# Rework of the opening RMS statistics of x: per-token column sums, root on a [P, 4] tile, spread through PSUM bank 5

A Trainium2 kernel in raw Bass, reviewed for correctness before it was run.

## The reference

~~~python
import jax, jax.numpy as jnp
from jax import lax
import numpy as np
D_MODEL = 2048
BATCH = 1
SEQ = 512
DEPTH = 2
GRID_W = 64
CTX_LEN = 256
HEAD_DIM = 128
N_Q_HEADS = 12
N_KV_HEADS = 4
GQA_GROUP = N_Q_HEADS // N_KV_HEADS
WINDOW = 128
BLOCK = WINDOW
ATTN_WIDTH = N_Q_HEADS * HEAD_DIM
KV_WIDTH = N_KV_HEADS * HEAD_DIM
FOURIER_WIDTH = D_MODEL - ATTN_WIDTH
FOURIER_GROUPS = 4
FOURIER_GROUP_DIM = FOURIER_WIDTH // FOURIER_GROUPS
MIX0_WIDTH = ATTN_WIDTH + FOURIER_WIDTH
SPLIT0 = (ATTN_WIDTH, ATTN_WIDTH + KV_WIDTH, ATTN_WIDTH + 2 * KV_WIDTH,
          ATTN_WIDTH + 2 * KV_WIDTH + FOURIER_WIDTH)
IN0_WIDTH = ATTN_WIDTH + 2 * KV_WIDTH + FOURIER_WIDTH + MIX0_WIDTH
POOL_WINDOWS = (2, 4, 8, 16)
POOL_GROUPS = len(POOL_WINDOWS)
POOL_WIDTH = D_MODEL
POOL_GROUP_DIM = POOL_WIDTH // POOL_GROUPS
IN1_WIDTH = 2 * POOL_WIDTH
ROPE_BASE = 10000.0
ROPE_PAIRS_PER_AXIS = HEAD_DIM // 4
RMS_EPS = 1e-6
kernel_name = "hybrid_swa_fourier_pool_prefix_dit"
def rmsnorm(x, g):
    xf = x.astype(jnp.float32)
    y = xf * lax.rsqrt(jnp.mean(xf * xf, axis=-1, keepdims=True) + RMS_EPS)
    return (y * g.astype(jnp.float32)).astype(x.dtype)
def adaln(cond, w_mod, b_mod):
    m = jax.nn.silu(cond) @ w_mod + b_mod
    return jnp.split(m, 3, axis=-1)
def axial_rope(rows):
    row = jnp.repeat(jnp.arange(rows, dtype=jnp.float32), GRID_W)
    col = jnp.tile(jnp.arange(GRID_W, dtype=jnp.float32), rows)
    inv = 1.0 / (ROPE_BASE ** (jnp.arange(ROPE_PAIRS_PER_AXIS, dtype=jnp.float32) / ROPE_PAIRS_PER_AXIS))
    ang = jnp.stack([row[:, None] * inv, col[:, None] * inv], axis=1)
    return jnp.cos(ang), jnp.sin(ang)
def apply_rope(x, cos, sin):
    B, S, H, _ = x.shape
    xr = x.reshape(B, S, H, 2, 2, ROPE_PAIRS_PER_AXIS).astype(jnp.float32)
    x1, x2 = xr[..., 0, :], xr[..., 1, :]
    cs, sn = cos[None, :, None], sin[None, :, None]
    out = jnp.stack([x1 * cs - x2 * sn, x2 * cs + x1 * sn], axis=-2)
    return out.reshape(B, S, H, HEAD_DIM).astype(x.dtype)
def sink_logits(sink, lead_shape):
    s = sink.astype(jnp.float32).reshape(1, N_KV_HEADS, GQA_GROUP, 1, 1)
    return jnp.broadcast_to(s, lead_shape + (1,))
def windowed_attention(q, k, v, k_ctx, v_ctx, sink):
    B, S = q.shape[:2]
    C = k_ctx.shape[1]
    nblk = S // BLOCK
    scale = HEAD_DIM ** -0.5
    pad = ((0, 0), (WINDOW, WINDOW), (0, 0), (0, 0))
    kp = jnp.pad(k, pad)
    vp = jnp.pad(v, pad)
    qb = q.reshape(B, nblk, BLOCK, N_KV_HEADS, GQA_GROUP, HEAD_DIM).transpose(1, 0, 2, 3, 4, 5)
    def attend_block(args):
        n, qn = args
        kw = lax.dynamic_slice_in_dim(kp, n * BLOCK, BLOCK + 2 * WINDOW, axis=1)
        vw = lax.dynamic_slice_in_dim(vp, n * BLOCK, BLOCK + 2 * WINDOW, axis=1)
        s_win = jnp.einsum('bqkgd,bjkd->bkgqj', qn, kw).astype(jnp.float32) * scale
        s_ctx = jnp.einsum('bqkgd,bjkd->bkgqj', qn, k_ctx).astype(jnp.float32) * scale
        kpos = n * BLOCK - WINDOW + jnp.arange(BLOCK + 2 * WINDOW)
        qpos = n * BLOCK + jnp.arange(BLOCK)
        valid = (jnp.abs(kpos[None, :] - qpos[:, None]) <= WINDOW) & (kpos >= 0)[None, :] & (kpos < S)[None, :]
        s_win = jnp.where(valid, s_win, -jnp.inf)
        logits = jnp.concatenate([sink_logits(sink, s_win.shape[:-1]), s_ctx, s_win], axis=-1)
        p = jax.nn.softmax(logits, axis=-1)
        p_ctx = p[..., 1:1 + C].astype(v.dtype)
        p_win = p[..., 1 + C:].astype(v.dtype)
        return (jnp.einsum('bkgqj,bjkd->bqkgd', p_ctx, v_ctx)
                + jnp.einsum('bkgqj,bjkd->bqkgd', p_win, vw))
    out = lax.map(attend_block, (jnp.arange(nblk), qb))
    return out.transpose(1, 0, 2, 3, 4, 5).reshape(B, S, ATTN_WIDTH)
def context_attention(q, k, v, sink):
    B, C = q.shape[:2]
    qg = q.reshape(B, C, N_KV_HEADS, GQA_GROUP, HEAD_DIM)
    s = jnp.einsum('bqkgd,bjkd->bkgqj', qg, k).astype(jnp.float32) * (HEAD_DIM ** -0.5)
    logits = jnp.concatenate([sink_logits(sink, s.shape[:-1]), s], axis=-1)
    p = jax.nn.softmax(logits, axis=-1)[..., 1:].astype(v.dtype)
    return jnp.einsum('bkgqj,bjkd->bqkgd', p, v).reshape(B, C, ATTN_WIDTH)
def fourier_mix(f, w_f):
    B, N, _ = f.shape
    fg = f.reshape(B, N, FOURIER_GROUPS, FOURIER_GROUP_DIM).astype(jnp.float32)
    z = jnp.fft.fft2(fg, axes=(1, 3), norm="ortho").real.astype(f.dtype)
    return jnp.einsum('bngc,gcd->bngd', z, w_f).reshape(B, N, FOURIER_WIDTH)
def multiscale_pool(u, w_grp, layer_scale):
    B, N, _ = u.shape
    ug = u.reshape(B, N, POOL_GROUPS, POOL_GROUP_DIM)
    cs = jnp.concatenate([jnp.zeros((B, 1, POOL_GROUPS, POOL_GROUP_DIM), jnp.float32),
                          jnp.cumsum(ug.astype(jnp.float32), axis=1)], axis=1)
    t = jnp.arange(N)[:, None]
    w = jnp.array(POOL_WINDOWS, dtype=jnp.int32)[None, :]
    lo = jnp.clip(t - w // 2, 0, N)
    hi = jnp.clip(t - w // 2 + w, 0, N)
    gidx = jnp.arange(POOL_GROUPS)[None, :]
    win_sum = cs[:, hi, gidx, :] - cs[:, lo, gidx, :]
    mean = win_sum / (hi - lo).astype(jnp.float32)[None, :, :, None]
    pooled = (mean - ug.astype(jnp.float32)).astype(u.dtype)
    y = jnp.einsum('bngc,gcd->bngd', pooled, w_grp).reshape(B, N, POOL_WIDTH)
    return y * layer_scale
def attn_fourier_layer(x, ctx, c, c_ctx, cos, sin, norm_g, w_mod, b_mod, w_in, sink, w_f, w_out, need_ctx_out):
    B, S, _ = x.shape
    C = ctx.shape[1]
    shift, scale, gate = adaln(c, w_mod, b_mod)
    shift_c, scale_c, gate_c = adaln(c_ctx, w_mod, b_mod)
    h = rmsnorm(x, norm_g) * (1.0 + scale[:, None]) + shift[:, None]
    hc = rmsnorm(ctx, norm_g) * (1.0 + scale_c) + shift_c
    q, k, v, f, z = jnp.split(h @ w_in, SPLIT0, axis=-1)
    q = apply_rope(q.reshape(B, S, N_Q_HEADS, HEAD_DIM), cos, sin)
    k = apply_rope(k.reshape(B, S, N_KV_HEADS, HEAD_DIM), cos, sin)
    v = v.reshape(B, S, N_KV_HEADS, HEAD_DIM)
    if need_ctx_out:
        qc, kc, vc, fc, zc = jnp.split(hc @ w_in, SPLIT0, axis=-1)
    else:
        kc, vc = jnp.split(hc @ w_in[:, ATTN_WIDTH:ATTN_WIDTH + 2 * KV_WIDTH], 2, axis=-1)
    kc = kc.reshape(B, C, N_KV_HEADS, HEAD_DIM)
    vc = vc.reshape(B, C, N_KV_HEADS, HEAD_DIM)
    y = jnp.concatenate([windowed_attention(q, k, v, kc, vc, sink), fourier_mix(f, w_f)], axis=-1)
    x = x + gate[:, None] * ((y * jax.nn.silu(z)) @ w_out)
    if need_ctx_out:
        qc = qc.reshape(B, C, N_Q_HEADS, HEAD_DIM)
        yc = jnp.concatenate([context_attention(qc, kc, vc, sink), fourier_mix(fc, w_f)], axis=-1)
        ctx = ctx + gate_c * ((yc * jax.nn.silu(zc)) @ w_out)
    return x, ctx
def pool_branch(h, w_in, w_grp, layer_scale, w_out):
    u, z = jnp.split(h @ w_in, 2, axis=-1)
    return (multiscale_pool(u, w_grp, layer_scale) * jax.nn.silu(z)) @ w_out
def pool_layer(x, ctx, c, c_ctx, norm_g, w_mod, b_mod, w_in, w_grp, layer_scale, w_out, need_ctx_out):
    shift, scale, gate = adaln(c, w_mod, b_mod)
    h = rmsnorm(x, norm_g) * (1.0 + scale[:, None]) + shift[:, None]
    x = x + gate[:, None] * pool_branch(h, w_in, w_grp, layer_scale, w_out)
    if need_ctx_out:
        shift_c, scale_c, gate_c = adaln(c_ctx, w_mod, b_mod)
        hc = rmsnorm(ctx, norm_g) * (1.0 + scale_c) + shift_c
        ctx = ctx + gate_c * pool_branch(hc, w_in, w_grp, layer_scale, w_out)
    return x, ctx
def setup_inputs(seed: int = 0) -> dict:
    key = jax.random.key(seed)
    ks = jax.random.split(key, 20)
    D = D_MODEL
    nrm = jax.random.normal
    f32 = jnp.float32
    return {
        "x": nrm(ks[0], (BATCH, SEQ, D), f32),
        "c": nrm(ks[1], (BATCH, D), f32),
        "ctx": nrm(ks[2], (BATCH, CTX_LEN, D), f32),
        "c_ctx": nrm(ks[3], (D,), f32),
        "l0_norm": 1.0 + 0.1 * nrm(ks[4], (D,), f32),
        "l0_w_mod": nrm(ks[5], (D, 3 * D), f32) * (0.5 * D ** -0.5),
        "l0_b_mod": 0.02 * nrm(ks[6], (3 * D,), f32),
        "l0_w_in": nrm(ks[7], (D, IN0_WIDTH), f32) * D ** -0.5,
        "l0_sink": nrm(ks[8], (N_Q_HEADS,), f32),
        "l0_w_f": nrm(ks[9], (FOURIER_GROUPS, FOURIER_GROUP_DIM, FOURIER_GROUP_DIM), f32) * FOURIER_GROUP_DIM ** -0.5,
        "l0_w_out": nrm(ks[10], (MIX0_WIDTH, D), f32) * MIX0_WIDTH ** -0.5,
        "l1_norm": 1.0 + 0.1 * nrm(ks[11], (D,), f32),
        "l1_w_mod": nrm(ks[12], (D, 3 * D), f32) * (0.5 * D ** -0.5),
        "l1_b_mod": 0.02 * nrm(ks[13], (3 * D,), f32),
        "l1_w_in": nrm(ks[14], (D, IN1_WIDTH), f32) * D ** -0.5,
        "l1_w_grp": nrm(ks[15], (POOL_GROUPS, POOL_GROUP_DIM, POOL_GROUP_DIM), f32) * POOL_GROUP_DIM ** -0.5,
        "l1_scale": 1.0 + 0.1 * nrm(ks[16], (POOL_WIDTH,), f32),
        "l1_w_out": nrm(ks[17], (POOL_WIDTH, D), f32) * POOL_WIDTH ** -0.5,
        "final_norm": 1.0 + 0.1 * nrm(ks[18], (D,), f32),
    }
def reference(x, c, ctx, c_ctx,
              l0_norm, l0_w_mod, l0_b_mod, l0_w_in, l0_sink, l0_w_f, l0_w_out,
              l1_norm, l1_w_mod, l1_b_mod, l1_w_in, l1_w_grp, l1_scale, l1_w_out,
              final_norm):
    ROWS = x.shape[1] // GRID_W
    cos, sin = axial_rope(ROWS)
    layer_params = [
        (l0_norm, l0_w_mod, l0_b_mod, l0_w_in, l0_sink, l0_w_f, l0_w_out),
        (l1_norm, l1_w_mod, l1_b_mod, l1_w_in, l1_w_grp, l1_scale, l1_w_out),
    ]
    for i in range(DEPTH):
        need_ctx_out = any(j % 2 == 0 for j in range(i + 1, DEPTH))
        if i % 2 == 0:
            x, ctx = attn_fourier_layer(x, ctx, c, c_ctx, cos, sin, *layer_params[i], need_ctx_out)
        else:
            x, ctx = pool_layer(x, ctx, c, c_ctx, *layer_params[i], need_ctx_out)
    return rmsnorm(x, final_norm)
_drawn_inputs = setup_inputs
def setup_inputs(seed=0):
    import zlib
    import numpy as np
    out = dict(_drawn_inputs(seed))
    spreads = {}
    factors = {'ctx': 4.68,
     'l0_norm': 4.558,
     'l0_b_mod': 7.149,
     'l0_sink': 8.0,
     'l1_b_mod': 4.23,
     'l1_scale': 15.145,
     'l1_norm': 3.361}
    for name, (base, spread) in spreads.items():
        noise = np.random.default_rng([zlib.crc32(name.encode()), seed]).standard_normal(out[name].shape)
        drawn = base * np.exp(spread * noise) if base else spread * noise
        out[name] = __import__('jax').numpy.asarray(drawn.astype(out[name].dtype))
    for name, factor in factors.items():
        out[name] = (out[name] * factor).astype(out[name].dtype)
    return out
~~~

## The kernel before

This version passed the check below.

Parts that the change does not touch are left out, as marked.

~~~python
from contextlib import ExitStack
import numpy as np
import concourse.bass as bass
from concourse import mybir
P = 128
D = 2048
SEQ = 512
CTX = 256
KT = D // P
GROUP = 4
QUADRANT = P // 4
COLS = GROUP * P
HALVES = KT // 2
HEADS, KV_HEADS = 12, 4
GQA = HEADS // KV_HEADS
BLOCKS = SEQ // P
CTX_TILES = CTX // P
STEPS = BLOCKS * GQA
FG = 4
POOL_WINDOWS = (16, 8, 4, 2)
PAD = 8
WIDE = SEQ + 2 * PAD
SCALE = float(P) ** -0.5
EPS = 1e-6
MASKED = -1.0e30
RAW_SLOTS = 4
# ... lines 27 to 29 left out
PAIRS = KT // 2
BATCHES = PAIRS * GROUP
BATCH_SLOTS = 4
RAW_LANDINGS = len(range(0, BATCHES, BATCH_SLOTS))
assert RAW_LANDINGS == len(range(1, BATCHES, BATCH_SLOTS))
B_K, B_V, B_F, B_Q, B_Z, B_O, B_U, B_Z1, B_O1 = starts(1, 1, 1, 3, 4, 4, 4, 4)
LOWER, UPPER = (0, 1, 2, 3), (4, 5, 6, 7)
BANKS = ([LOWER, (6, 7, 4, 5), (2, 3, 0, 1), UPPER, LOWER, UPPER] + [LOWER] * 4 + [UPPER, LOWER] * 8)
POOL_BANKS = (UPPER, LOWER, UPPER, LOWER)
M_O, M_U, M_LATE_U, M_O1, M_END = starts(7, 4, 1, 2, 2)[1:]
M_SCALE, M_SHIFT = 2 * GROUP, 3 * GROUP
EARLY_JOBS = [(2,) * 7 + (0,), (2,) * 7 + (0,), (2,) + (1,) * 7, (2,) + (1,) * 7, (2, 2) + (1,) * 6]
# ... lines 42 to 44 left out
RENORMED_PAIRS = {(2, 1): 0, (3, 0): 1, (3, 1): 2}
EARLY = KT - GROUP
SQ_X, SQ_C, SQ_0, SQ_1 = starts(KT, PAIRS, KT)
SUM_0, SUM_1, SUM_END = starts(2 + KT, 2 + KT - GROUP)
PIECES, PIECES_BEFORE = 8, 3
V_C, V_BM0, V_BMB, V_G0, V_G1, V_GF, V_LS, V_SINK, V_END = starts(
    2 * KT, 4 * KT, 4 * KT, KT, KT, KT, KT, HEADS)
ALU = mybir.AluOpType
ACT = mybir.ActivationFunctionType
AX = mybir.AxisListType
# ... lines 55 to 57 left out
class Chain:
    def __init__(self, eng, sem):
        self.eng, self.sem, self.base, self.n = eng, sem, 0, 0
    def link(self, ins):
        self.n += 1
        ins.then_inc(self.sem, 1)
# ... lines 64 to 75 left out
UNIT_SLOTS = (2, 4, 6, 7, 9, 10, 13)
QUERY_SLOTS = (2, 5, 8)
TILE_SLOTS = (2, 4, 6, 7, 9, 11)
BANK_STEPS = (3, 2, 2, 2, 3, 2, 2, 3, 2, 2, 3, 2, 2, 2)
assert sum(BANK_STEPS) == GROUP * HALVES
BLOCK_SLOTS = (4, 7, 10, 13)
GAINED_TILES = 3 * GROUP
LATE_BANKS = [(0, 0, 6), (0, 1, 7), (1, 0, 0), (1, 1, 1), (2, 0, 2), (3, 0, 3), (2, 1, 4), (3, 1, 5)]
HALVED = HALVES - 3
OUTPUTS_BESIDE = (0, 2, 5, 6)
TURNED_EARLY = 1
MIXER_SLOT, FFT_SLOT = 5, 1
# ... lines 88 to 95 left out
KEY_STEPS = opening_steps(3, (2, 1, 1, 0, 0, 1, 1, 1, 1) + (0, 2) * 10, 0, GROUP * HALVES)
CONTEXT_STEPS = opening_steps(7, (4, 0, 0, 0, 2) + (0, 2) * 10, 0, GROUP * HALVES)
SUM_X_STEP, SUM_C_STEP = 1, 5
AWAKE_STEP, AWAKE_PRODUCTS = 3, 5
CONTEXT_SLOTS = 4
BY_TILES = 2
SPLIT_ORDER = [(p, v) for p in range(PAIRS) for v in range(2)]
def split_at(p, v):
    return 2 * SPLIT_ORDER.index((p, v))
MASK_TILES = 3 + CTX_TILES + 1
HALF = SEQ // 2
QUARTER = HALF // 2
COSINE_TILES = 3
FT_COLS = (QUARTER + 1, QUARTER + 1, QUARTER, QUARTER, QUARTER - 1)
FT_TILES = len(FT_COLS)
*FT_FROM, TURN_COLS = starts(*FT_COLS)
_, C_ODD, S_ODD, S_EVEN, _ = starts(QUARTER + 1, QUARTER, QUARTER, QUARTER - 1)
FT_INTO = (0, 0, C_ODD, S_ODD, S_EVEN)
def build(nc, mod0, weights, modb, cond_in, xT, ctxT, vectors, wf, final_in, ident_in, masks_in, rope_in, dft_tok_in,
          dft_ch_in, edges_in, outT):
    with ExitStack() as whole:
        def sb(name, shape, dt, scope=whole):
            return scope.enter_context(nc.sbuf_tensor(name, shape, dt))
        def sem(name):
            return whole.enter_context(nc.semaphore(name))
# ... lines 121 to 196 left out
        ps = whole.enter_context(nc.psum_tensor("ps", [P, 8, 512], F32))
        ps_flat = ps[:].rearrange("p b n -> p (b n)")
        ROW_BANKS, TOK_BANK, ROOT_BANK = (6, 7), 4, 5
# ... lines 200 to 215 left out
        S_END = 6 * 512 - 256
# ... lines 217 to 219 left out
        first_key_landed, key_landed = sem("first_key_landed"), sem("key_landed")
        x_landed = [sem(f"x_landed{i}") for i in range(4)]
        res_landed = sem("res_landed")
        ctx_landed, vec_landed, rope_landed = sem("ctx_landed"), sem("vec_landed"), sem("rope_landed")
        fft_landed, attn_landed, stored = sem("fft_landed"), sem("attn_landed"), sem("stored")
        ones_ready, own = sem("ones_ready"), sem("own")
        cond_tanh, cond_ready = sem("cond_tanh"), sem("cond_ready")
        mod_used, mod0_ready, tokens_summed = sem("mod_used"), sem("mod0_ready"), sem("tokens_summed")
        sinks_ready, sink_placed, masking_begun = sem("sinks_ready"), sem("sink_placed"), sem("masking_begun")
        acc_step, modv_ready = sem("acc_step"), sem("modv_ready")
        cond_row_landed, cond_row_tanh = sem("cond_row_landed"), sem("cond_row_tanh")
        cond_row_ready = sem("cond_row_ready")
        squared, sq_summed, sq_added = sem("squared"), sem("sq_summed"), sem("sq_added")
        ctx_added, ctx_root_ready = sem("ctx_added"), sem("ctx_root_ready")
        ctx_root_spread, ctx_eye_landed = sem("ctx_root_spread"), sem("ctx_eye_landed")
        ssum_hi_ready, ssum_lo_ready = sem("ssum_hi_ready"), sem("ssum_lo_ready")
        ssum_done, var_ready, rstd_ready = sem("ssum_done"), sem("var_ready"), sem("rstd_ready")
        hi_ready, lo_ready, weights_used = sem("hi_ready"), sem("lo_ready"), sem("weights_used")
        tile_ready, split_hi, split_done = sem("tile_ready"), sem("split_hi"), sem("split_done")
        bank_done, bank_free = sem("bank_done"), sem("bank_free")
        cbank_done, cbank_free = sem("cbank_done"), sem("cbank_free")
        roped = sem("roped")
        mixer_done, mixer_ready = sem("mixer_done"), sem("mixer_ready")
        ft_done, ft_ready, fft_done, fft_free = sem("ft_done"), sem("ft_ready"), sem("fft_done"), sem("fft_free")
        fold_ready, odd_ready = sem("fold_ready"), sem("odd_ready")
        swapped, swap_begun, piece_hi, piece_ready = sem("swapped"), sem("swap_begun"), sem("piece_hi"), sem("piece_ready")
        scores_done, negmax_ready = sem("scores_done"), sem("negmax_ready")
        exp_done, probs_ready, turned = sem("exp_done"), sem("probs_ready"), sem("turned")
        pt_hi_ready, pt_ready, pv_done, y_done = sem("pt_hi_ready"), sem("pt_ready"), sem("pv_done"), sem("y_done")
        tanh_done = sem("tanh_done")
        ubuf_free = sem("ubuf_free")
# ... lines 251 to 264 left out
        def _(sp):
            def load(src, slot):
                sp.dma_start(raw[:, slot].rearrange("p a n -> p (a n)"), src).then_inc(raw_landed[slot], 16)
            def load_batch(k):
                for r in range(2):
                    slot = 2 * (k % BATCH_SLOTS) + r
                    landed = raw_landed[slot] if slot < RAW_SLOTS else batch_landed[slot - RAW_SLOTS]
                    sp.dma_start(mod_units[slot].rearrange("p a n -> p (a n)"), mod0[2 * k + r]).then_inc(landed, 16)
            for q in range(4):
                sp.dma_start(main[:, 4 * q:4 * q + 4].rearrange("p t n -> p (t n)"), xT[q]).then_inc(x_landed[q], 16)
            for k in range(BATCHES):
                if k >= BATCH_SLOTS:
                    sp.wait_ge(mod_used, k + 1 - BATCH_SLOTS)
                load_batch(k)
                if k % GROUP == GROUP - 1 and k < BY_TILES * GROUP:
                    u = k // GROUP
                    if u:
                        sp.wait_ge(lo_ready, u)
                    sp.dma_start(key_raw.rearrange("p a n -> p (a n)"), weights[u]).then_inc(first_key_landed, 16)
                if k == GROUP - 1:
                    sp.dma_start(ctx_t.rearrange("p t n -> p (t n)"), ctxT).then_inc(ctx_landed, 16)
                    sp.dma_start(ctx_eye, ident_in).then_inc(ctx_eye_landed, 16)
            for j in range(RAW_SLOTS):
                sp.wait_ge(mod_used, BATCHES - 3 + j // 2)
                load(weights[HALVES + j], j)
            with sp.Fori(1, (G_END - 1) * HALVES // RAW_SLOTS) as q:
                for j in range(RAW_SLOTS):
                    sp.wait_ge(lo_ready, q * RAW_SLOTS + (HALVES + j + 1 - RAW_SLOTS))
                    load(weights[q * RAW_SLOTS + (HALVES + j)], j)
            for t in range(0, KT, 2):
                sp.wait_ge(out_ready, t + 2)
                sp.dma_start(outT[0, t // 2], finals[:, t:t + 2].rearrange("p t n -> p (t n)")).then_inc(stored, 16)
            for j, (g, b, _) in enumerate(LATE_BANKS):
                if j % 2 == 0:
                    sp.wait_ge(late_scaled, j // 2 + 1)
                else:
                    sp.wait_ge(out_ready, KT + j // 2 + 1)
                sp.dma_start(outT[1, b * GROUP + g], late_finals[:, b, g]).then_inc(stored, 16)
            sp.wait_ge(stored, 16 * (KT // 2 + len(LATE_BANKS)))
        @block.gpsimd
        def _(pool):
# ... lines 306 to 318 left out
            pool.dma_start(edges, edges_in).then_inc(attn_landed, 16)
            pool.dma_start(ident, ident_in).then_inc(attn_landed, 16)
            pool.dma_start(masks[:].rearrange("p a n -> p (a n)"), masks_in).then_inc(attn_landed, 16)
            for j in range(2):
# ... lines 323 to 330 left out
        def _(act):
            def hi(n, j, grp=0, free=True):
                if isinstance(n, int) and n == G_K and j < HALVES:
                    landed, first = (first_key_landed, 0) if j < BY_TILES else (key_landed, BY_TILES)
# ... lines 335 to 343 left out
                last = isinstance(n, int) and n == G_END - 1 and HALVES - 2 <= j < HALVES
                nc.scalar.copy(last_hi[j - HALVES] if last else w_hi[:, j % 2], src).then_inc(hi_ready, 1)
            def square(t):
                if t >= 3:
                    act.wait_ge(sq_summed, t - 2)
                nc.scalar.activation(tmp[:, t % 2, 0:SEQ] if t else rstd_x, main[:, t], ACT.Square).then_inc(squared, 1)
            def square_context(j):
                if j == 0:
# ... lines 352 to 354 left out
                nc.scalar.activation(context_square(j), ctx_t[:, 2 * j:2 * j + 2].rearrange("p t n -> p (t n)"),
                                     ACT.Square).then_inc(squared, 1)
            def root(k, dst):
                act.wait_ge(var_ready, k)
                nc.scalar.activation(dst, dst, ACT.Sqrt).then_inc(rstd_ready, 1)
            def split(index, x, dst, bias=None):
                act.wait_ge(tile_ready, index + 1 - (KT if index >= H_L1 else 0))
# ... lines 362 to 366 left out
            def group(n, b, evac=None, ctx_banks=None, side=None, grp=0, begun=False):
                for s in range(HALVES - 1):
                    if s or not begun:
                        hi(n, s + 2, grp=grp)
                    if side:
                        side(s)
                if evac:
                    for m in range(GROUP):
                        act.wait_ge(bank_done, b * GROUP + m + 1)
                        nc.scalar.copy(evac(m), ps[:, BANKS[b][m]]).then_inc(bank_free, 1)
                else:
                    act.wait_ge(bank_done, (b + 1) * GROUP)
                if ctx_banks:
                    act.wait_ge(cbank_done, ctx_banks)
                hi(n, HALVES + 1)
            act.dma_start(vec[:], vectors).then_inc(vec_landed, 16)
            act.wait_ge(vec_landed, 16)
            nc.scalar.activation(scratch[:, 0:2 * KT], vec[:, V_C:V_BM0], ACT.Tanh,
                                 scale=0.5).then_inc(cond_tanh, 1)
            def split_pair(p, v):
                for r in range(2):
                    t = 2 * p + r
                    x, dst = ((main[:, t], h_hi[:, t]), (ctx_t[:, t], hc_hi[:, t]))[v]
                    split(H_X + split_at(p, v) + r, x, dst, mod0_v[:, 0, t, v:v + 1])
            for t in range(KT):
                if t % 4 == 0:
                    act.wait_ge(x_landed[t // 4], 16)
                square(t)
            nc.scalar.activation(stat[:, 0, 0:1], vec[:, V_G0:V_G0 + 1], ACT.Sqrt, scale=0.0)
            hi(G_K, 0, free=False)
            root(1, rstd_x)
            split_pair(0, 0)
            for j in range(PAIRS):
                square_context(j)
            act.wait_ge(var_ready, 2)
            nc.scalar.activation(tok_stat[:, 0, 0:CTX_TILES], tok_stat[:, 1, 0:CTX_TILES],
                                 ACT.Sqrt).then_inc(ctx_root_ready, 1)
            split_pair(0, 1)
            nc.scalar.copy(rstd_c, ps[:, 5, 0:CTX]).then_inc(rstd_ready, 1)
            hi(G_K, 1, free=False)
            split_pair(1, 0)
            split_pair(1, 1)
            for p in range(2, PAIRS):
                hi(G_K, p)
                split_pair(p, 0)
                split_pair(p, 1)
# ... lines 413 to 446 left out
            for m in range(GROUP):
                act.wait_ge(bank_done, m + 1)
                nc.scalar.copy(keys[:, m], ps[:, BANKS[B_K][m]]).then_inc(bank_free, 1)
            act.wait_ge(cbank_done, GROUP)
            hi(G_K, HALVES + 1)
# ... lines 452 to 462 left out
            def fourier_beside(s):
# ... lines 464 to 470 left out
                if 0 <= f < FG:
# ... lines 472 to 475 left out
                    nc.scalar.copy(main[:, f, 0:HALF + 1:HALF], out[:, 0:QUARTER + 1:QUARTER])
                    nc.scalar.copy(tmp[:, f % 2, 0:SEQ - S_ODD], out[:, S_ODD:]).then_inc(odd_ready, 1)
            group(G_Q, B_Q, lambda m: main[:, GROUP + m], side=fourier_beside)
            group(G_Q + 1, B_Q + 1, lambda m: main[:, 2 * GROUP + m],
# ... lines 480 to 508 left out
            def attention(i, first=False, last=False):
                for k in range(STEPS + 2):
# ... lines 511 to 518 left out
                    if 1 <= k <= STEPS:
                        act.wait_ge(turned, i * STEPS + k)
                        nc.scalar.copy(*turned_tiles(k - 1, pt_hi)).then_inc(pt_hi_ready, 1)
                    if k < STEPS and (k or first):
                        exponent(i, k)
# ... lines 524 to 580 left out
            def pooled_hi(g, kt):
                act.wait_ge(ubuf_free, GROUP * (g + 1) + kt + 1)
                if g:
                    act.wait_ge(p_used, GROUP * (g - 1) + kt + 1)
                nc.scalar.copy(p_hi[:, kt], pooled[:, GROUP * g + kt]).then_inc(p_hi_ready, 1)
            def renormed_hi(p):
                for t in (2 * p, 2 * p + 1):
# ... lines 588 to 636 left out
            for i in range(GROUP - 1):
                group(G_O1 + i, B_O1 + i, side=gate_beside(GROUP - 1) if i == 0 else None, grp=1)
                residual_squares(B_O1 + i, SUM_1 + i * GROUP, i * GROUP, range(GROUP if i < GROUP - 2 else 2))
                if i == 0:
                    act.dma_start(eye, ident_in).then_inc(eye_landed, 16)
                    nc.scalar.activation(stat[:, 0, 0:1], vec[:, V_G0:V_G0 + 1], ACT.Sqrt, scale=0.0)
                if i < GROUP - 2:
# ... lines 644 to 651 left out
            def half_root(h):
                act.wait_ge(tok_ready, h + 1)
                nc.scalar.activation(tok_stat[:, 0, 2 * h:2 * h + 2], tok_stat[:, 1, 2 * h:2 * h + 2],
                                     ACT.Sqrt).then_inc(root_ready, 1)
            for s in range(HALVES - 2):
                hi(G_END - 1, s + 2, grp=1, free=s < HALVES - 4)
# ... lines 658 to 668 left out
            for j in range(0, len(LATE_BANKS), 2):
                g, b, bank = LATE_BANKS[j]
                act.wait_ge(late_turned, j + 1)
                nc.scalar.activation(late_finals[:, b, g], ps[:, bank], ACT.Identity,
                                     scale=tok_stat[:, 0, 2 + b:3 + b]).then_inc(late_scaled, 1)
        @block.vector
        def _(dve):
            chain = Chain(dve, own)
            modv_flat = modv[:].rearrange("p a t -> p (a t)")
            def lo(n, j):
                dve.wait_ge(hi_ready, n * HALVES + (j + 1))
                src = key_raw if isinstance(n, int) and n == G_K and j < HALVES else raw[:, j % RAW_SLOTS]
# ... lines 681 to 691 left out
            def reduced(cg):
                dve.wait_ge(acc_step, cg * HALVES + HALVES)
                chain.link(nc.vector.tensor_tensor(modsum[:], modacc[:, 0], modacc[:, 1], ALU.add))
                nc.vector.tensor_tensor(modv_flat[:, bass.ds(cg * GROUP, GROUP)], modsum[:],
                                        vec[:, bass.ds(cg * GROUP + V_BMB, GROUP)], ALU.add).then_inc(modv_ready, 1)
            def set_of_jobs(cg):
                def at(s):
# ... lines 699 to 712 left out
            def group(n, jobs=None, finish=None, side=None, last=False, begun=False):
# ... lines 714 to 724 left out
                if not last:
                    lo(n, HALVES + 1)
            def variance(k, sums, dst, n):
                if k > 2:
                    dve.wait_ge(ssum_done, k - 2)
                if k > 1:
                    dve.wait_ge(var_ready, k - 1)
                chain.link(nc.vector.tensor_scalar(scratch[:, 0:n], sums, 1.0 / D, EPS, ALU.mult, ALU.add))
                nc.vector.reciprocal(dst, scratch[:, 0:n]).then_inc(var_ready, 1)
            def normed(x, dst, g, r):
                nc.vector.scalar_tensor_tensor(out=dst, in0=x, scalar=g, in1=r, op0=ALU.mult,
# ... lines 736 to 745 left out
            def rotate_part(k, x, t, part):
# ... lines 747 to 751 left out
                else:
                    nc.vector.tensor_tensor(x, x, t, ALU.add).then_inc(roped, 1)
            def rotate_beside(first, x):
                def side(s):
# ... lines 756 to 760 left out
            def residual(b, t0, layer_gate):
                for m in range(GROUP):
                    dve.wait_ge(bank_done, b * GROUP + (m + 1))
                    t = t0 + m
                    nc.vector.scalar_tensor_tensor(out=main[:, t], in0=ps[:, BANKS[b][m]],
                                                   scalar=modv[:, layer_gate, t:t + 1], in1=main[:, t], op0=ALU.mult,
                                                   op1=ALU.add).then_inc(bank_free, 1)
            def clear_sum():
                for half in range(2):
                    nc.vector.memset(ssum[:, half * CTX:(half + 1) * CTX], 0.0).then_inc(sq_added, 1)
            def add_squares(index, added, tiles=range(GROUP)):
                for m in tiles:
                    dve.wait_ge(squared, index + (m + 1))
                    dve.wait_ge(sq_added, added + (m + 2))
                    nc.vector.tensor_tensor(ssum, ssum, tmp[:, m % 2, 0:SEQ], ALU.add).then_inc(sq_added, 1)
            def gate_tile(i, m):
                dve.wait_ge(tanh_done, i * GROUP + (m + 1))
# ... lines 778 to 782 left out
                nc.vector.scalar_tensor_tensor(out=x, in0=x, scalar=0.5, in1=t,
                                               op0=ALU.mult, op1=ALU.mult).then_inc(tile_ready, 1)
            nc.vector.memset(ones, 1.0).then_inc(ones_ready, 1)
            nc.vector.memset(cond_cols, 0.0)
            dve.wait_ge(cond_tanh, 1)
            c_in = vec[:, V_C:V_BM0].rearrange("p (t v) -> p t v", v=2)
            chain.link(nc.vector.scalar_tensor_tensor(out=cond[:], in0=cond_t, scalar=1.0, in1=c_in,
                                                      op0=ALU.add, op1=ALU.mult))
            chain.link(nc.vector.tensor_scalar(cond[:], cond[:], 0.5, None, ALU.mult))
            nc.vector.tensor_copy(cond_cols[:, :, 0:2], cond[:]).then_inc(cond_ready, 1)
            sinks = vec[:, V_SINK:V_END]
            nc.vector.tensor_scalar(sinks, sinks, -1.0, None, ALU.mult).then_inc(sinks_ready, 1)
            for t in range(1, KT):
                dve.wait_ge(squared, t + 1)
                if t > 1:
                    dve.wait_ge(sq_summed, t - 1)
                nc.vector.tensor_tensor(rstd_x, rstd_x, tmp[:, t % 2, 0:SEQ], ALU.add).then_inc(sq_summed, 1)
            dve.wait_ge(tokens_summed, 1)
            variance(1, ps[:, 0], rstd_x, SEQ)
            biases = vec[:, V_BM0:V_BMB].rearrange("p (a t v) -> p a t v", a=2, v=2)
            def modulation(p):
                pair = slice(2 * p, 2 * p + 2)
                dve.wait_ge(mod_used, GROUP * (p + 1))
                chain.link(nc.vector.transpose(mod_turned, ps[:, ROW_BANKS[p % 2], 0:P]))
                turned = mod_turned.rearrange("p (a t q) -> p a t q", a=2, q=QUADRANT)[:, :, :, 0:2]
                nc.vector.tensor_tensor(mod0_v[:, :, pair], turned, biases[:, :, pair], ALU.add).then_inc(mod0_ready, 1)
                dve.wait_ge(mod0_ready, p + 1)
                for v in range(2):
                    ins = nc.vector.scalar_tensor_tensor(out=gain[:, v, pair], in0=mod0_v[:, 1, pair, v], scalar=1.0,
                                                         in1=vec[:, V_G0 + 2 * p:V_G0 + 2 * p + 2], op0=ALU.add,
                                                         op1=ALU.mult)
                chain.link(ins)
            def split_pair(p, v):
                x, rstd_v, hi_part, lo_part = ((main, rstd_x, h_hi, h_lo), (ctx_t, rstd_c, hc_hi, hc_lo))[v]
                if v and p == 0:
                    rstd_v = ps[:, 5, 0:CTX]
                for t in (2 * p, 2 * p + 1):
                    normed(x[:, t], x[:, t], gain[:, v, t:t + 1], rstd_v)
                if v == 0 and p:
                    lo(G_K, p)
                for r in range(2):
                    t = 2 * p + r
                    split(H_X + split_at(p, v) + r, x[:, t], hi_part[:, t], lo_part[:, t], mod0_v[:, 0, t, v:v + 1])
            modulation(0)
            lo(G_K, 0)
            dve.wait_ge(rstd_ready, 1)
            split_pair(0, 0)
            for j in range(1, PAIRS):
                dve.wait_ge(squared, SQ_C + j + 1)
                if j > 1:
                    dve.wait_ge(ctx_added, j - 1)
                nc.vector.tensor_tensor(sum_c, sum_c, context_square(j), ALU.add).then_inc(ctx_added, 1)
            dve.wait_ge(tokens_summed, 2)
            chain.link(nc.vector.tensor_scalar(tok_stat[:, 0, 0:CTX_TILES], ps[:, 5, 0:CTX_TILES], 1.0 / D, EPS,
                                               ALU.mult, ALU.add))
            nc.vector.reciprocal(tok_stat[:, 1, 0:CTX_TILES], tok_stat[:, 0, 0:CTX_TILES]).then_inc(var_ready, 1)
            dve.wait_ge(ctx_root_spread, 1)
            split_pair(0, 1)
            modulation(1)
            split_pair(1, 0)
            dve.wait_ge(rstd_ready, 2)
            split_pair(1, 1)
            for p in range(2, PAIRS):
                modulation(p)
                split_pair(p, 0)
                split_pair(p, 1)
            lo(G_K, HALVES)
            for k in range(2):
                half = slice(k * (D // 2), (k + 1) * (D // 2))
                dve.wait_ge(cond_row_tanh, k + 1)
                nc.vector.scalar_tensor_tensor(out=cond_row[:, half], in0=row_tanh, scalar=1.0,
                                               in1=cond_row[:, half], op0=ALU.add,
                                               op1=ALU.mult).then_inc(cond_row_ready, 1)
            def finish_keys():
                for m in range(GROUP):
# ... lines 858 to 878 left out
            def fourier_beside(s):
# ... lines 880 to 882 left out
                if 0 <= g < FG:
# ... lines 884 to 889 left out
                    nc.vector.tensor_tensor(main[:, g, 1:HALF:2], cosine, sine, ALU.subtract)
                    nc.vector.tensor_tensor(main[:, g, SEQ - 1:HALF:-2], cosine, sine, ALU.add).then_inc(fft_free, 1)
            finish_keys()
            lo(G_K, HALVES + 1)
# ... lines 894 to 913 left out
            def maximum(i, k):
# ... lines 915 to 924 left out
                nc.vector.tensor_tensor_reduce(
                    out=masked, in0=raw_scores, in1=mask, scale=-SCALE, scalar=probs[par][:, last:last + 1],
                    op0=ALU.add, op1=ALU.min, accum_out=stat[:, 1, par:par + 1]).then_inc(negmax_ready, 1)
            def probabilities(i, k):
                par = k % 2
# ... lines 930 to 933 left out
            def attention(i, first=False, last=False):
                for k in range(STEPS + 2):
                    if k in BLOCK_SLOTS:
                        n = BLOCK_SLOTS.index(k)
                        dve.wait_ge(pv_done, i * BLOCKS + (n + 1))
                        nc.vector.tensor_scalar(main[:, bass.ds(i * GQA + FG, GQA), n * P:(n + 1) * P],
                                                ps[:, 7, P:512].rearrange("p (j q) -> p j q", j=GQA),
# ... lines 941 to 969 left out
                    if k == STEPS and not last:
                        keys_and_first_queries(i + 1)
                        dve.wait_ge(y_done, i * BLOCKS + (BLOCKS - 1))
                        gate_tile(i, 0)
                    if k == STEPS + 1 and not last:
                        gate_tile(i, 1)
                        lo(i + G_Z, HALVES)
                dve.wait_ge(y_done, i * BLOCKS + BLOCKS)
                if last:
                    lo(i + G_Z, HALVES + 1)
# ... lines 980 to 1010 left out
            for i in range(GROUP):
                if i == 0:
                    dve.wait_ge(modv_ready, GROUP)
                if i == GROUP - 1:
                    dve.wait_ge(modv_ready, M_SCALE)
                    nc.vector.scalar_tensor_tensor(out=gain[:, 2], in0=modv[:, 1], scalar=1.0, in1=vec[:, V_G1:V_GF],
                                                   op0=ALU.add, op1=ALU.mult).then_inc(gain_ready, 1)
                    nc.vector.tensor_scalar(vec[:, V_LS:V_SINK], vec[:, V_LS:V_SINK], 0.5, None, ALU.mult)
                group(G_O + i, set_of_jobs(M_O + i), lambda: residual(B_O + i, i * GROUP, 0),
# ... lines 1020 to 1054 left out
            def root_beside(s):
# ... lines 1056 to 1060 left out
                if s == HALVES - 2:
                    dve.wait_ge(rstd_ready, 3)
            def pool_beside(g):
                def side(s):
# ... lines 1065 to 1088 left out
            def gate_pooled(g, m):
                t, turned = g * GROUP + m, tmp[:, m % 2, 0:SEQ]
                dve.wait_ge(tanh_done, KT + t + 1)
                nc.vector.scalar_tensor_tensor(out=turned, in0=turned, scalar=1.0, in1=ps[:, BANKS[B_Z1 + g][m]],
                                               op0=ALU.add, op1=ALU.mult).then_inc(bank_free, 1)
                dve.wait_ge(bank_free, (B_Z1 + g) * GROUP + m + 1)
                nc.vector.tensor_tensor(pooled[:, t], pooled[:, t], turned, ALU.mult).then_inc(tile_ready, 1)
# ... lines 1096 to 1118 left out
            def half_residual(h, m):
                dve.wait_ge(bank_done, (B_O1 + 3 + h) * GROUP + m + 1)
                t = EARLY + m
                nc.vector.scalar_tensor_tensor(out=main[:, t, halves[h]], in0=half_banks[h][m],
                                               scalar=modv[:, 3, t:t + 1], in1=main[:, t, halves[h]], op0=ALU.mult,
                                               op1=ALU.add).then_inc(bank_free, 1)
            def half_variance(h):
                dve.wait_ge(tok_summed, h + 1)
                cols = slice(2 * h, 2 * h + 2)
                chain.link(nc.vector.tensor_scalar(tok_stat[:, 0, cols], ps[:, TOK_BANK, cols], 1.0 / D, EPS,
                                                   ALU.mult, ALU.add))
                nc.vector.reciprocal(tok_stat[:, 1, cols], tok_stat[:, 0, cols]).then_inc(tok_ready, 1)
            def half_outputs(tiles):
                dve.wait_ge(root_spread, 1)
# ... lines 1133 to 1182 left out
        def _(pe):
            def mm(out, lhsT, rhs, start, stop):
                return nc.tensor.matmul(out, lhsT, rhs, start=start, stop=stop, skip_group_check=True)
            def three(out, a_hi, a_lo, b_hi, b_lo, start, stop):
# ... lines 1187 to 1212 left out
                    ins.then_inc(bank_done, 1)
                elif m == GROUP - 1:
                    ins.then_inc(weights_used, 1)
            def group(n, b, split_base=None, beside=None):
                for s in range(HALVES):
                    if split_base is not None:
                        pe.wait_ge(split_done, split_base + 2 * s + 2)
                    if s == 0:
                        pe.wait_ge(bank_free, (b - 1) * GROUP)
                    for m in range(GROUP):
                        unit(n, s, m, BANKS[b][m])
                    if beside:
                        beside(s)
            def sum_x():
                pe.wait_ge(sq_summed, KT - 1)
                mm(ps[:, 0], ones, rstd_x, True, True).then_inc(tokens_summed, 1)
            def sum_context():
                pe.wait_ge(ctx_added, PAIRS - 1)
                for b in range(2 * CTX_TILES):
                    n = b % CTX_TILES
                    ins = mm(ps[:, 5, n:n + 1], sum_c[:, b * P:(b + 1) * P], ones[:, 0:1], b == 0,
                             b == 2 * CTX_TILES - 1)
                ins.then_inc(tokens_summed, 1)
            def spread_context_root():
                pe.wait_ge(ctx_root_ready, 1)
                pe.wait_ge(ctx_eye_landed, 16)
                for b in range(CTX_TILES):
                    ins = mm(ps[:, 5, b * P:(b + 1) * P], tok_stat[:, 0, b:b + 1].broadcast_to([P, P]), ctx_eye, b == 0, True)
                ins.then_inc(ctx_root_spread, 1)
            def modulate(k):
                p, b = divmod(k, GROUP)
                if b == 0 and p >= 2:
                    pe.wait_ge(mod0_ready, p - 1)
                for j in range(GROUP):
                    slot = 2 * (k % BATCH_SLOTS) + j // 2
                    if j % 2 == 0:
                        landed = raw_landed[slot] if slot < RAW_SLOTS else batch_landed[slot - RAW_SLOTS]
                        pe.wait_ge(landed, (k // BATCH_SLOTS + 1) * 16)
                    kt = GROUP * b + j
                    for i in range(0, P, QUADRANT):
                        ins = mm(ps[i:i + QUADRANT, ROW_BANKS[p % 2], 0:P], cond_cols[:, kt],
# ... lines 1254 to 1263 left out
            def key_chunk(index):
# ... lines 1265 to 1267 left out
                if index == 0:
                    pe.wait_ge(var_ready, 1)
                if u < BY_TILES:
                    if m % 2 == 0:
# ... lines 1272 to 1279 left out
            def context_chunk(index):
# ... lines 1281 to 1283 left out
                if index == 0:
                    pe.wait_ge(rstd_ready, 2)
                ins = context_bank(u, m)
                if u == HALVES - 1:
                    ins.then_inc(cbank_done, 1)
                elif m == GROUP - 1:
                    ins.then_inc(weights_used, 1)
            pe.wait_ge(ones_ready, 1)
            pe.wait_ge(cond_ready, 1)
            for k, (key_part, context_part) in enumerate(zip(KEY_STEPS, CONTEXT_STEPS)):
                if k == SUM_C_STEP + 1:
                    spread_context_root()
                if k < BATCHES:
                    modulate(k)
                if k == SUM_X_STEP:
                    sum_x()
                if k == AWAKE_STEP:
                    keep_awake()
                if k == SUM_C_STEP:
                    sum_context()
                for index in key_part:
                    key_chunk(index)
                for index in context_part:
                    context_chunk(index)
            for s in range(HALVES):
                pe.wait_ge(lo_ready, G_V * HALVES + s + 1)
                for m in range(GROUP):
                    if s == 0 and m >= 2:
                        pe.wait_ge(cbank_free, 2 * m - 2)
                    ins = token_bank(s, m, BANKS[B_V][m])
                    if s == HALVES - 1:
                        ins.then_inc(bank_done, 1)
# ... lines 1316 to 1364 left out
            def scores(i, k):
# ... lines 1366 to 1373 left out
                three(ps[:, 4, at:512], qh, ql, k_hi[:, window], k_lo[:, window], True, True)
                three(ps[:, 5, 0:CTX], qh, ql, k_hi[:, past], k_lo[:, past], True, True).then_inc(scores_done, 1)
            def turn(i, k):
                pe.wait_ge(probs_ready, i * STEPS + (k + 1))
                if k and k % GQA == 0:
                    pe.wait_ge(y_done, i * BLOCKS + k // GQA)
                for t in range(score_width(k) // P):
                    ins = nc.tensor.transpose(ps_flat[:, 6 * 512 + t * P:6 * 512 + (t + 1) * P],
# ... lines 1382 to 1393 left out
            def attention(i, first=False):
# ... lines 1395 to 1406 left out
                for k, count in enumerate(BANK_STEPS):
# ... lines 1408 to 1415 left out
                    filler(count - 1 if first and k == 0 else count)
                pe.wait_ge(y_done, i * BLOCKS + BLOCKS)
            attention(0, first=True)
            with pe.Fori(1, KV_HEADS) as i:
# ... lines 1420 to 1422 left out
            def sum_squares(s):
                if s == 2:
                    pe.wait_ge(bank_free, (B_O + GROUP) * GROUP)
                    pe.wait_ge(ssum_lo_ready, 1)
                    mm(ps[:, 0], ones_r[:], ssum_hi, True, False)
                    mm(ps[:, 0], ones_r[:], ssum_lo, False, True).then_inc(ssum_done, 1)
            group(G_U, B_U, H_L1, beside=sum_squares)
            pe.wait_ge(var_ready, 3)
            for i in range(1, GROUP):
                group(G_U + i, B_U + i)
# ... lines 1433 to 1595 left out
def kernel(**inputs):
# ... lines 1597 to 1601 left out
    for name, a in {**layouts(**{k: np.asarray(v) for k, v in inputs.items()}), **constants()}.items():
        arrays[f"in_{name}"] = np.ascontiguousarray(a)
        args.append(nc.dram_tensor(f"in_{name}", a.shape, mybir.dt.from_np(a.dtype), kind="ExternalInput").ap())
    out = nc.dram_tensor("out", (2, KT // 2, P, SEQ), F32, kind="ExternalOutput").ap()
# ... lines 1606 to 1612 left out
~~~

## The change

The opening norm of `x` used to take reciprocal and square root over a full [128, 512] tile that already held each token's sum on every partition. The change sums the squares into one column per 128-token block, so tokens lie on partitions and the statistics run on only four columns of `tok_stat`. The tensor engine then spreads the roots back across partitions with a broadcast operand and the identity, as the context path already does. The first pair of tiles reads the spread root straight from PSUM, while the scalar engine copies it to `rstd_x` for the later pairs; the identity load moves to the scalar queue so that it lands in time.

~~~diff
--- before.py
+++ after.py
@@ -231,8 +231,9 @@
         cond_row_ready = sem("cond_row_ready")
         squared, sq_summed, sq_added = sem("squared"), sem("sq_summed"), sem("sq_added")
         ctx_added, ctx_root_ready = sem("ctx_added"), sem("ctx_root_ready")
         ctx_root_spread, ctx_eye_landed = sem("ctx_root_spread"), sem("ctx_eye_landed")
+        x_root_ready, x_root_spread = sem("x_root_ready"), sem("x_root_spread")
         ssum_hi_ready, ssum_lo_ready = sem("ssum_hi_ready"), sem("ssum_lo_ready")
         ssum_done, var_ready, rstd_ready = sem("ssum_done"), sem("var_ready"), sem("rstd_ready")
         hi_ready, lo_ready, weights_used = sem("hi_ready"), sem("lo_ready"), sem("weights_used")
         tile_ready, split_hi, split_done = sem("tile_ready"), sem("split_hi"), sem("split_done")
@@ -282,9 +283,8 @@
                         sp.wait_ge(lo_ready, u)
                     sp.dma_start(key_raw.rearrange("p a n -> p (a n)"), weights[u]).then_inc(first_key_landed, 16)
                 if k == GROUP - 1:
                     sp.dma_start(ctx_t.rearrange("p t n -> p (t n)"), ctxT).then_inc(ctx_landed, 16)
-                    sp.dma_start(ctx_eye, ident_in).then_inc(ctx_eye_landed, 16)
             for j in range(RAW_SLOTS):
                 sp.wait_ge(mod_used, BATCHES - 3 + j // 2)
                 load(weights[HALVES + j], j)
             with sp.Fori(1, (G_END - 1) * HALVES // RAW_SLOTS) as q:
@@ -379,8 +379,9 @@
                 if ctx_banks:
                     act.wait_ge(cbank_done, ctx_banks)
                 hi(n, HALVES + 1)
             act.dma_start(vec[:], vectors).then_inc(vec_landed, 16)
+            act.dma_start(ctx_eye, ident_in).then_inc(ctx_eye_landed, 16)
             act.wait_ge(vec_landed, 16)
             nc.scalar.activation(scratch[:, 0:2 * KT], vec[:, V_C:V_BM0], ACT.Tanh,
                                  scale=0.5).then_inc(cond_tanh, 1)
             def split_pair(p, v):
@@ -392,10 +393,13 @@
                 if t % 4 == 0:
                     act.wait_ge(x_landed[t // 4], 16)
                 square(t)
             nc.scalar.activation(stat[:, 0, 0:1], vec[:, V_G0:V_G0 + 1], ACT.Sqrt, scale=0.0)
+            act.wait_ge(var_ready, 1)
+            nc.scalar.activation(tok_stat[:, 0], tok_stat[:, 1], ACT.Sqrt).then_inc(x_root_ready, 1)
+            act.wait_ge(x_root_spread, 1)
+            nc.scalar.copy(rstd_x, ps[:, 5]).then_inc(rstd_ready, 1)
             hi(G_K, 0, free=False)
-            root(1, rstd_x)
             split_pair(0, 0)
             for j in range(PAIRS):
                 square_context(j)
             act.wait_ge(var_ready, 2)
@@ -797,9 +801,10 @@
                 if t > 1:
                     dve.wait_ge(sq_summed, t - 1)
                 nc.vector.tensor_tensor(rstd_x, rstd_x, tmp[:, t % 2, 0:SEQ], ALU.add).then_inc(sq_summed, 1)
             dve.wait_ge(tokens_summed, 1)
-            variance(1, ps[:, 0], rstd_x, SEQ)
+            chain.link(nc.vector.tensor_scalar(tok_stat[:, 0], ps[:, 0, 0:BLOCKS], 1.0 / D, EPS, ALU.mult, ALU.add))
+            nc.vector.reciprocal(tok_stat[:, 1], tok_stat[:, 0]).then_inc(var_ready, 1)
             biases = vec[:, V_BM0:V_BMB].rearrange("p (a t v) -> p a t v", a=2, v=2)
             def modulation(p):
                 pair = slice(2 * p, 2 * p + 2)
                 dve.wait_ge(mod_used, GROUP * (p + 1))
@@ -813,20 +818,19 @@
                                                          op1=ALU.mult)
                 chain.link(ins)
             def split_pair(p, v):
                 x, rstd_v, hi_part, lo_part = ((main, rstd_x, h_hi, h_lo), (ctx_t, rstd_c, hc_hi, hc_lo))[v]
-                if v and p == 0:
-                    rstd_v = ps[:, 5, 0:CTX]
+                if p == 0:
+                    rstd_v = ps[:, 5, 0:(SEQ, CTX)[v]]
                 for t in (2 * p, 2 * p + 1):
                     normed(x[:, t], x[:, t], gain[:, v, t:t + 1], rstd_v)
-                if v == 0 and p:
+                if v == 0:
                     lo(G_K, p)
                 for r in range(2):
                     t = 2 * p + r
                     split(H_X + split_at(p, v) + r, x[:, t], hi_part[:, t], lo_part[:, t], mod0_v[:, 0, t, v:v + 1])
             modulation(0)
-            lo(G_K, 0)
-            dve.wait_ge(rstd_ready, 1)
+            dve.wait_ge(x_root_spread, 1)
             split_pair(0, 0)
             for j in range(1, PAIRS):
                 dve.wait_ge(squared, SQ_C + j + 1)
                 if j > 1:
@@ -838,8 +842,9 @@
             nc.vector.reciprocal(tok_stat[:, 1, 0:CTX_TILES], tok_stat[:, 0, 0:CTX_TILES]).then_inc(var_ready, 1)
             dve.wait_ge(ctx_root_spread, 1)
             split_pair(0, 1)
             modulation(1)
+            dve.wait_ge(rstd_ready, 1)
             split_pair(1, 0)
             dve.wait_ge(rstd_ready, 2)
             split_pair(1, 1)
             for p in range(2, PAIRS):
@@ -1224,19 +1229,27 @@
                     if beside:
                         beside(s)
             def sum_x():
                 pe.wait_ge(sq_summed, KT - 1)
-                mm(ps[:, 0], ones, rstd_x, True, True).then_inc(tokens_summed, 1)
+                for b in range(BLOCKS):
+                    ins = mm(ps[:, 0, b:b + 1], rstd_x[:, b * P:(b + 1) * P], ones[:, 0:1], b == 0, True)
+                ins.then_inc(tokens_summed, 1)
+            def spread_x_root():
+                pe.wait_ge(x_root_ready, 1)
+                pe.wait_ge(ctx_eye_landed, 16)
+                for b in range(BLOCKS):
+                    ins = mm(ps[:, 5, b * P:(b + 1) * P], tok_stat[:, 0, b:b + 1].broadcast_to([P, P]), ctx_eye, b == 0, True)
+                ins.then_inc(x_root_spread, 1)
             def sum_context():
                 pe.wait_ge(ctx_added, PAIRS - 1)
+                pe.wait_ge(rstd_ready, 1)
                 for b in range(2 * CTX_TILES):
                     n = b % CTX_TILES
                     ins = mm(ps[:, 5, n:n + 1], sum_c[:, b * P:(b + 1) * P], ones[:, 0:1], b == 0,
                              b == 2 * CTX_TILES - 1)
                 ins.then_inc(tokens_summed, 1)
             def spread_context_root():
                 pe.wait_ge(ctx_root_ready, 1)
-                pe.wait_ge(ctx_eye_landed, 16)
                 for b in range(CTX_TILES):
                     ins = mm(ps[:, 5, b * P:(b + 1) * P], tok_stat[:, 0, b:b + 1].broadcast_to([P, P]), ctx_eye, b == 0, True)
                 ins.then_inc(ctx_root_spread, 1)
             def modulate(k):
@@ -1296,8 +1309,10 @@
                 if k < BATCHES:
                     modulate(k)
                 if k == SUM_X_STEP:
                     sum_x()
+                if k == SUM_X_STEP + 1:
+                    spread_x_root()
                 if k == AWAKE_STEP:
                     keep_awake()
                 if k == SUM_C_STEP:
                     sum_context()
~~~

## The check

The check is the build for the chip, then a run in the instruction-level simulator with its race detector on. The run must end, and the outputs must be finite and agree with the reference within bounds. The ways it can end:

A. it passes
B. a data race: two accesses to the same memory (SBUF, PSUM or DRAM) that nothing orders, a PSUM bank conflict among them
C. a semaphore race: a wait that different increments can meet, or an increment or clear that is not ordered with a wait and can change what the wait sees
D. deadlock or hang: instructions wait on each other for ever, whether the build finds the cycle, the simulator stops, or the run times out
E. NaN or inf turns up in an output or on the way
F. wrong values: finite, but they differ from the reference by more than the check allows
G. a read of memory that was never written or still holds another tile's data, or an access out of bounds
H. the build refuses the kernel: no space, an operand or instruction that the hardware rules do not allow, or a check of the builder such as low-precision accumulation
I. the chip stops the program with an error

## The review, before the run

**Bank 5, the riskiest place.** `spread_x_root` writes it at step 2. ACT (`nc.scalar.copy(rstd_x, ps[:, 5])`) and DVE (`normed` with `ps[:, 5, 0:SEQ]`) both read it after `x_root_spread >= 1`. The next writer is `sum_context` at step 5.
- ACT's copy is ordered before that write by the new `pe.wait_ge(rstd_ready, 1)`.
- DVE's two reads have no direct wait, but there is a chain. ACT's `split_pair(0, 0)` waits on `tile_ready` for both tiles and comes before `square_context`. `squared` then gates the DVE adds, and `ctx_added >= 7` gates PE. This assumes `normed` raises `tile_ready`; its tail is not shown.
- Nothing orders the ACT read against the DVE reads. No bytes conflict. The Trainium skill's PSUM page says that two engines reading one bank and quadrant at once still collide on silicon. In practice DVE first needs `mod_used >= 4`, so `modulate(3)`, which PE issues after the spread. ACT's copy will most likely be over by then, but no semaphore says so. The old context path did order its copy behind the DVE reads.
- `keep_awake` runs at step 3 and its body is not shown. If it writes bank 5, it overwrites the root while it is being read. Choosing bank 5 and adding a wait for it, rather than taking bank 4, suggests the author knew which banks were free.

**Bank 0.** PE writes columns 0 to 3 and DVE reads `ps[:, 0, 0:BLOCKS]` after `tokens_summed >= 1`. That read is chained before the reciprocal that raises `var_ready`. `key_chunk(0)` still waits for `var_ready >= 1`. Safe.

**Written bits.** `start` is `b == 0` in both new loops. The first product clears the bank's bits and later blocks overwrite disjoint columns. `sum_context` clears the bank again. Safe.

**`tok_stat`.** DVE writes row 0, then row 1 behind `chain.link`. ACT writes row 0 after `var_ready >= 1`, and PE reads it after `x_root_ready`. DVE's context reuse comes after its wait on `x_root_spread`, which follows both the ACT read and the PE read. Later code uses columns up to 4 (`2 * h:2 * h + 2`), so a full row should match `BLOCKS`.

**`rstd_x`.** PE reads it in `sum_x`. ACT overwrites it only after a chain that starts from that product. DVE's `split_pair(1, 0)` now waits for `rstd_ready >= 1`. Safe.

**`ctx_eye`.** The old SP load preceded SP's first semaphore wait, so issuing it from ACT loses no ordering. PE waits for 16 once at step 2, and program order covers the second use at step 6.

**Counts.** `rstd_ready` is raised by the `rstd_x` copy (1), the `rstd_c` copy (2) and the later root (3). `var_ready` still goes 1, 2, 3. `tokens_summed` goes 1, 2. The new semaphores are each raised once. No increments compete for a wait.

**Deadlock.** PE blocks at step 2 on squares, variance and root, none of which needs `modulate(3)`. DVE computes the variance before `modulation(0)`. `lo(G_K, 0)` now follows the first `normed` calls and needs `hi_ready >= 1`. ACT gives that after the copy and the first key load, which SP issues before its first wait. SP's `lo_ready >= 1` at k = 7 needs PE only through step 3. No cycle.

**Layout and numerics.** `rstd_x[:, block].T @ ones[:, 0:1]` gives token sums on partitions. The broadcast root times identity gives `out[m, n] = root[n]`, the layout that `normed` wants. Operand forms match the passing context path. `normed` takes one PSUM tensor, and 512 fp32 values fill one bank.

Least trusted: concurrent access to bank 5 between steps 2 and 5, meaning the unordered ACT and DVE reads and the hidden `keep_awake`.

A 0.71, B 0.16, C 0.02, D 0.03, E 0.01, F 0.03, G 0.02, H 0.02, I 0.00
Forecast: A.

## The result

The version failed with a data race.

~~~text
PsumBankConflict: PSUM bank conflict (core 0): DVE READ(ps) and the earlier Activation READ(ps) both use PSUM bank 5, partitions 0-31, and nothing orders them: the earlier instruction is Activation instruction #22 and engine DVE is only synchronized with Activation instructions through #21. Two engines may not access one 2048-byte PSUM bank within the same 32-partition quadrant at the same time, reads included and whether or not their bytes overlap (here partitions 0-127 on Activation and 0-127 on DVE): the bank is one single-ported RAM per partition and the hardware does not arbitrate. On trn2 the NEFF runs to completion and NRT reports TRAINIUM_NC_ERROR_TYPE_PSUM_COLLISION (NRT_EXEC_COMPLETED_WITH_ERR, code 1004), a colliding read can return corrupted data and a colliding Activation or DVE write is mostly dropped; measured for every pairing of a PE write, an Activation read or write and a DVE read or write in one block, clean across quadrants and across banks. Order the two with a semaphore wait, or put them on different banks. (neuron-cc's scheduler fences such pairs, in a pass concourse does not run; Tile serializes the accesses to each PSUM bank.)
Prior Instruction I-335 : ACT TensorCopy wait:S[x_root_spread]>=1 out=[dt.float32@kvmem_set+4096:[[7168, 128], [1, 512]]] in=[dt.float32@ps_set+2560:[[4096, 128], [1, 512]]]  update:S[rstd_ready]++1
Current Instruction I-2102 : DVE TensorScalarPtr wait:S[x_root_spread]>=1 out=[dt.float32@main_set:[[8192, 128], [1, 512]]] in=[dt.float32@main_set:[[8192, 128], [1, 512]], dt.float32@gain_set:[[48, 128], [1, 1]], dt.float32@ps_set+2560:[[4096, 128], [1, 512]]] op0=AluOpType.mult reverse0=False op1=AluOpType.mult reverse1=False apply_transpose=False is_tensor_scalar_addr=False is_scalar_tensor_tensor=True is_tensor_tensor_scan=False negate_second_output=False  update:S[tile_ready]++1
~~~

## The repair

A later version passed the same check. Against the failing version:

~~~diff
--- before.py
+++ after.py
@@ -813,43 +813,42 @@
                 nc.vector.tensor_tensor(mod0_v[:, :, pair], turned, biases[:, :, pair], ALU.add).then_inc(mod0_ready, 1)
                 dve.wait_ge(mod0_ready, p + 1)
                 for v in range(2):
                     ins = nc.vector.scalar_tensor_tensor(out=gain[:, v, pair], in0=mod0_v[:, 1, pair, v], scalar=1.0,
                                                          in1=vec[:, V_G0 + 2 * p:V_G0 + 2 * p + 2], op0=ALU.add,
                                                          op1=ALU.mult)
                 chain.link(ins)
             def split_pair(p, v):
                 x, rstd_v, hi_part, lo_part = ((main, rstd_x, h_hi, h_lo), (ctx_t, rstd_c, hc_hi, hc_lo))[v]
-                if p == 0:
-                    rstd_v = ps[:, 5, 0:(SEQ, CTX)[v]]
+                if v and p == 0:
+                    rstd_v = ps[:, 5, 0:CTX]
                 for t in (2 * p, 2 * p + 1):
                     normed(x[:, t], x[:, t], gain[:, v, t:t + 1], rstd_v)
                 if v == 0:
                     lo(G_K, p)
                 for r in range(2):
                     t = 2 * p + r
                     split(H_X + split_at(p, v) + r, x[:, t], hi_part[:, t], lo_part[:, t], mod0_v[:, 0, t, v:v + 1])
             modulation(0)
-            dve.wait_ge(x_root_spread, 1)
+            dve.wait_ge(rstd_ready, 1)
             split_pair(0, 0)
             for j in range(1, PAIRS):
                 dve.wait_ge(squared, SQ_C + j + 1)
                 if j > 1:
                     dve.wait_ge(ctx_added, j - 1)
                 nc.vector.tensor_tensor(sum_c, sum_c, context_square(j), ALU.add).then_inc(ctx_added, 1)
             dve.wait_ge(tokens_summed, 2)
             chain.link(nc.vector.tensor_scalar(tok_stat[:, 0, 0:CTX_TILES], ps[:, 5, 0:CTX_TILES], 1.0 / D, EPS,
                                                ALU.mult, ALU.add))
             nc.vector.reciprocal(tok_stat[:, 1, 0:CTX_TILES], tok_stat[:, 0, 0:CTX_TILES]).then_inc(var_ready, 1)
             dve.wait_ge(ctx_root_spread, 1)
             split_pair(0, 1)
             modulation(1)
-            dve.wait_ge(rstd_ready, 1)
             split_pair(1, 0)
             dve.wait_ge(rstd_ready, 2)
             split_pair(1, 1)
             for p in range(2, PAIRS):
                 modulation(p)
                 split_pair(p, 0)
                 split_pair(p, 1)
             lo(G_K, HALVES)
             for k in range(2):
~~~

## Which parts matter

Each of these was run through the same check:

- only the part of the repair at lines 822 to 823 (from `if p == 0:`) of the failing version: failed with a data race ("RaceCondition: Single-core race (core 0) / READ(kvmem) without proper synchronization with prior op WRITE(kvmem) which is Activation instruction #22, but this READ is only synchronized with Activation instructions through #21. / Prior Instruction I-335 : ACT TensorCopy wait:S[x_root_spread]>=1 out=[dt.float32@kvmem_set+4096:[[7168, 128], [1, 512]]] in=[dt.float32@ps_set+2560:[[4096, 128], [1, 512]]]  update:S[rstd_ready]++1")
- only the part of the repair at lines 832 to 832 (from `dve.wait_ge(x_root_spread, 1)`) of the failing version: passed the check
- only the part of the repair at lines 846 to 846 (from `dve.wait_ge(rstd_ready, 1)`) of the failing version: failed with a data race, as before

## Why

The fault is two reads of PSUM bank 5 by two engines, released by the same semaphore value. On ACT the change adds `act.wait_ge(x_root_spread, 1)` and then `nc.scalar.copy(rstd_x, ps[:, 5])`. On DVE it adds `dve.wait_ge(x_root_spread, 1)`, and `split_pair(0, 0)` then reads `ps[:, 5, 0:SEQ]`, because `rstd_v = ps[:, 5, 0:(SEQ, CTX)[v]]` now holds for `v == 0` as well. Both reads cover 128 partitions and 512 columns, so they share every quadrant of the bank.

PE raises `x_root_spread` once, at the end of `spread_x_root` in step 2. That increment proves that the ACT root which raised `x_root_ready` is done. It proves nothing about the copy, which is issued after it. This agrees with the message: DVE is synchronized with ACT "through #21", and the copy, shown with `update:S[rstd_ready]++1`, is #22. The DVE instruction carries no offset in `main_set` or `gain_set`, so it is the first `normed`, t = 0.

The only other thing that delays DVE there is `modulation(0)`, with `dve.wait_ge(mod_used, GROUP * (p + 1))`, that is 4. PE meets it with `modulate` in steps 0 to 3. PE's first printed wait for `rstd_ready`, which the copy raises, is in `sum_context`, at step 5. No path therefore leads from the end of the copy to the first DVE read. DVE may come later in time, but no semaphore says so.

The older context path has the same two readers in a safe order. ACT's `split_pair(0, 1)` waits on `tile_ready`, which the message shows `normed` raising, and only then copies `rstd_c`. The new x path puts the copy before ACT's `split_pair(0, 0)`, so that order is lost.

The deciding line of the repair is `dve.wait_ge(rstd_ready, 1)` before `split_pair(0, 0)`. Alone it passed the check, with DVE still reading bank 5. It is a real cure: the copy raises `rstd_ready` when it completes, so the ACT read is over before DVE starts.

The change of `rstd_v` back to `rstd_x` for `v == 0` is not a cure by itself. Alone it failed: DVE then no longer reads bank 5 for x, but it reads `rstd_x` after `x_root_spread` only, while ACT may still be writing it. The conflict over the bank became a read of `rstd_x` that nothing orders after its write. Together with the wait it is sound, but the run of the wait alone shows that it is not needed.

Removing the later `dve.wait_ge(rstd_ready, 1)` before `split_pair(1, 0)` has nothing to do with the cure. Alone it failed as before. With the earlier wait in place the later one is redundant, since DVE has already passed the same value.

The passing run of the wait alone also bears on the rest of the change. It keeps the column sums, the spread, the moved `ctx_eye` load and the DVE reads of bank 5, and no other fault was reported. That includes `keep_awake` and the later write by `sum_context`.

Moving the ACT copy behind ACT's `split_pair(0, 0)`, as in the context path, would be another order to try; not run. The evidence does not settle whether the two reads overlapped in time, nor what either form of the repair costs in speed.

## On a chip

It can do harm if the two reads overlap: the Trainium skill's page on PSUM reports that a ScalarE read and a VectorE read of one bank and quadrant raise `PSUM_COLLISION`, return mostly wrong data, and end the run with status 1004. Whether they would overlap here depends on when `mod_used` reaches 4 relative to ACT's copy, which nothing shown measures.

## The review in hindsight

The review named the cause and chose another letter. It wrote "Nothing orders the ACT read against the DVE reads", recalled that two reads collide on silicon, and noted that "The old context path did order its copy behind the DVE reads." Letter B includes a PSUM bank conflict, so these sentences already made the forecast.

The step that went wrong is the dismissal: "In practice DVE first needs `mod_used >= 4`" and "ACT's copy will most likely be over by then, but no semaphore says so." A guess about timing was allowed to outweigh a missing order, although the check runs a race detector. "No bytes conflict" was true, and the review rightly added that the unit of conflict is the bank and quadrant.

The code settled it before any run. Both engines waited for the same `x_root_spread >= 1`, the copy came after that on ACT, and PE's first printed wait for `rstd_ready` stood in `sum_context` at step 5, after the `modulate` steps that release DVE.

The other findings held up: the chain through `tile_ready`, `squared` and `ctx_added` to the next PE write, the counts and the layout. The run with only the DVE wait changed passed with all of these in place. The doubt about `keep_awake` was fair but turned out empty.

## What to carry to other kernels

When one semaphore value releases two engines, list what each does next and check whether both touch the same PSUM bank and quadrant. Two reads count as a conflict, and delay through an unrelated wait is not an order. When a change copies a pattern that already passes, check that the order between its two readers was copied too. Moving one reader to the SBUF copy needs an order that starts from the completion of that copy, or the conflict becomes an unordered read of that copy.
